# A change to a kernel

A Trainium2 kernel in raw Bass. Each change is traced through the code before it is run; then its result is given, and at the end why.

## The inputs

From the reference program:

~~~python
D_MODEL = 1024
BATCH = 1
SEQ = 1024
DEPTH = 1
DEC_BATCH = 8
DEC_SEQ = 1
PAST_LEN = 8192
PAGE_SIZE = 128
GLA_HEADS = 4
GLA_DK = 64
GLA_DV = 128
GLA_LOWRANK = 16
GLA_TAU = 16.0
GLA_CHUNK = 64
GLA_QK = GLA_HEADS * GLA_DK
GLA_V = GLA_HEADS * GLA_DV
ML_HEADS = 4
ML_D = 128
ML_CHUNK = 64
ML_W = ML_HEADS * ML_D
S5_GROUP = 16
S5_GROUPS = 32
S5_P = 64
S5_WIDTH = S5_GROUP * S5_GROUPS
MEM_LEN = 256
X_HEADS = 4
X_DH = D_MODEL // X_HEADS
D_FF = 2816
CONV_W = 3
EPS = 1e-6
NEG_BIG = -1e30
IN_SPLIT_SIZES = (GLA_QK, GLA_QK, GLA_V, GLA_V, GLA_LOWRANK,
                  ML_W, ML_W, ML_W, ML_W, ML_HEADS, ML_HEADS,
                  S5_WIDTH, D_MODEL, D_MODEL, D_MODEL)
W_IN_COLS = sum(IN_SPLIT_SIZES)
kernel_name = 'hybrid_gla_mlstm_s5_decoder_step'
~~~

The reference program's inputs, by name, type and shape:

~~~text
x_prompt: float32 [1, 1024, 1024]
x_sample: float32 [8, 1, 1024]
mem_prompt: float32 [1, 256, 1024]
cache_mem_k: float32 [1, 8, 256, 4, 256]
cache_mem_v: float32 [1, 8, 256, 4, 256]
state_gla: float32 [1, 8, 4, 64, 128]
state_mlstm_c: float32 [1, 8, 4, 128, 128]
state_mlstm_n: float32 [1, 8, 4, 128]
state_mlstm_m: float32 [1, 8, 4]
state_s5_re: float32 [1, 8, 32, 64]
state_s5_im: float32 [1, 8, 32, 64]
state_ffn_conv: float32 [1, 8, 2, 5632]
norm_mix: float32 [1, 1024]
w_in: float32 [1, 1024, 7192]
w_gla_alpha: float32 [1, 16, 256]
b_gla_alpha: float32 [1, 256]
gla_head_norm: float32 [1, 512]
b_mlstm_i: float32 [1, 4]
b_mlstm_f: float32 [1, 4]
mlstm_head_norm: float32 [1, 512]
s5_lam_re: float32 [1, 32, 64]
s5_lam_im: float32 [1, 32, 64]
s5_log_dt: float32 [1, 32]
s5_b_re: float32 [1, 32, 64, 16]
s5_b_im: float32 [1, 32, 64, 16]
s5_c_re: float32 [1, 32, 16, 64]
s5_c_im: float32 [1, 32, 16, 64]
s5_d: float32 [1, 512]
s5_w_glu: float32 [1, 512, 512]
w_branch_a: float32 [1, 512, 1024]
w_branch_b: float32 [1, 512, 1024]
w_branch_c: float32 [1, 512, 1024]
w_out: float32 [1, 1024, 1024]
norm_cross: float32 [1, 1024]
norm_mem: float32 [1, 1024]
w_cq: float32 [1, 1024, 1024]
w_ck: float32 [1, 1024, 1024]
w_cv: float32 [1, 1024, 1024]
w_co: float32 [1, 1024, 1024]
norm_ffn: float32 [1, 1024]
w_ffn_up: float32 [1, 1024, 5632]
ffn_conv_w: float32 [1, 3, 5632]
ffn_conv_b: float32 [1, 5632]
w_ffn_down: float32 [1, 2816, 1024]
norm_final: float32 [1024]
~~~

## The kernel

This version passes the check below. Parts that the changes do not touch are left out, as marked.

~~~python
import concourse.bass as bass
from concourse import mybir
from contextlib import ExitStack
import math
import numpy as np
F32 = mybir.dt.float32
F32R = mybir.dt.float32r
U8 = mybir.dt.uint8
ACT = mybir.ActivationFunctionType
ALU = mybir.AluOpType
AX = mybir.AxisListType
D = 1024
# ... lines 13 to 27 left out
SL_ZC = 21
SL_MQ, SL_GLU, SL_MV = 25, 33, 35
SL_GQ, SL_GKV = 39, 41
SL_MO = 47
SL_Z = 51
# ... lines 33 to 39 left out
GR_GLU = 15
# ... lines 41 to 69 left out
FILL_SLAB = [n for first, count in ((SL_ZC, 4), (SL_MQ, 8), (SL_GQ, 8), (SL_Z, 20)) for n in range(first, first + count)]
FILL_SCALE = [1.0] * 4 + [128.0 ** -0.5] * 4 + [1.0] * 4 + [64.0 ** -0.5] * 2 + [1.0] * 26
FILLED = len(FILL_SLAB)
# ... lines 73 to 89 left out
def program(nc, I, O):
    ctx = ExitStack()
    with ctx:
# ... lines 93 to 97 left out
        ps = ctx.enter_context(nc.psum_tensor("ps", [128, 8, 512], F32))
# ... lines 99 to 118 left out
        GAIN = SC[:, 0:40].rearrange("p (a b) -> p a b", b=8)
# ... lines 120 to 122 left out
        NRM = cst("NRM", [128, 16])
# ... lines 124 to 128 left out
        def acc(slot):
            return ps[:, 3 * slot:3 * slot + 3, 0:TG]
        def t3(ap):
            return ap.rearrange("p (a b) -> p a b", b=TG)
# ... lines 133 to 141 left out
        act_step, dve_step = sem("act_step"), sem("dve_step")
# ... lines 143 to 146 left out
        def sp_weights(sp):
# ... lines 148 to 158 left out
            first = FILL_SLAB[-1] + 5
            for j in range(first):
                if j - 4 in FILL_SLAB:
                    g = FILL_SLAB.index(j - 4)
                    sp.wait_ge(fl_free, g + 1)
                    sp.dma_start(I["spill"][g], staged(g)).then_inc(fl_stored, 16)
                slab(j)
                if j - 4 in FILL_SLAB:
                    for q in range(4):
                        if FILL_SLAB.index(j - 4) + 1 == filled(f"s{q}a") // KT:
                            toeplitz(q)
            assert (N_SLABS - first) % 2 == 0 and first % 2 == 1
            with sp.Fori(0, (N_SLABS - first) // 2) as i:
                for s in range(2):
                    sp.wait_ge(w_lo, i * 2 + s + first - 1)
                    src = I["wslabs"][bass.ds(i * 2 + s + first, 1)].rearrange("a p k m -> (a p) k m")
                    sp.dma_start(WRAW[:, (s + 1) % 2], src).then_inc(w_loaded[(s + 1) % 2], 16)
        def act_hi(act, n, slot, loaded, done):
            act.wait_ge(w_loaded[slot], loaded)
            if done is not None:
                act.wait_ge(acc_ready, done)
            nc.scalar.activation(WH[:, slot], WRAW[:, slot], ACT.Copy).then_inc(w_hi, 1)
        def dve_lo(dve, n, slot):
            dve.wait_ge(w_hi, n + 1)
            nc.vector.tensor_tensor(WL[:, slot], WRAW[:, slot], WH[:, slot].bitcast(F32),
                                    ALU.subtract).then_inc(w_lo, 1)
        def split_step(pe, out, slot, xh, xl, w, k, nk):
            for t in range(len(out)):
                pe.matmul(out[t], WH[:, slot, w, :], xh(k, t), start=(k == 0), stop=False)
                pe.matmul(out[t], WH[:, slot, w, :], xl(k, t), start=False, stop=False)
            for t in range(len(out)):
                last = pe.matmul(out[t], WL[:, slot, w, :], xh(k, t), start=False, stop=(k == nk - 1))
            return last
        def split_product(pe, out, slot, xh, xl, k0, nk, step=1):
            for k in range(nk):
                last = split_step(pe, out, slot, xh, xl, k0 + k * step, k, nk)
            return last
        def xh_cols(k, t):
            return XH[:, k, t * TG:(t + 1) * TG]
        def xl_cols(k, t):
            return XL[:, k, t * TG:(t + 1) * TG]
        def banks(slot):
            return [ps[:, 3 * slot + t, 0:TG] for t in range(NTG)]
        fl_ready, fl_free, fl_stored = sem("fl_ready"), sem("fl_free"), sem("fl_stored")
        def staged(g):
            return (STAGE if g < 12 else STAGE2)[:, :]
        def filled(point):
            return sum(k for p, k in FILL[:FILL_AT[point] + 1])
        def fill_bank(g):
            return (g + 1) % 2 if g < 4 else 0
        def pe_fill(pe, point):
            done = filled(point)
            for f in range(done - FILL[FILL_AT[point]][1], done):
                g, k = divmod(f, KT)
                if k == 0:
                    pe.wait_ge(w_lo, FILL_SLAB[g] + 1)
                    if g < 2:
                        evacuated(pe, G_SU + 3 + g)
                    else:
                        pe.wait_ge(fl_free, g if g >= 4 else g - 1)
                last = split_step(pe, banks(fill_bank(g)), FILL_SLAB[g] % 2, xh_cols, xl_cols, k, k, KT)
                if k == KT - 1:
# ... lines 221 to 234 stand in the diff
        def pe_project(pe, n0, g0, count, xh=None, xl=None):
            xh, xl = xh or xh_cols, xl or xl_cols
            def one(n, free, slot, gslot):
                pe.wait_ge(w_lo, n + 1)
                pe.wait_ge(acc_free[gslot], free)
                split_product(pe, banks(gslot), slot, xh, xl, 0, KT).then_inc(acc_ready, 1)
            if count > 1:
                with pe.Fori(0, count // 2) as i:
                    for s in range(2):
                        one(i * 2 + (n0 + s), i + (g0 + s) // 2, (n0 + s) % 2, (g0 + s) % 2)
            if count % 2:
                one(n0 + count - 1, (g0 + count - 1) // 2, (n0 + count - 1) % 2, (g0 + count - 1) % 2)
        def act_project(act, n0, g0, count, dst, z0, scale=1.0):
            def one(n, g, slot, gslot, z, half):
                act.wait_ge(acc_ready, g + 1)
                nc.scalar.activation(t3(dst[:, bass.ts(z, N)]), acc(gslot), ACT.Copy,
                                     scale=scale).then_inc(acc_free[gslot], 1)
                act_hi(act, n + 2, slot, half, None)
            if count > 1:
                with act.Fori(0, count // 2) as i:
                    for s in range(2):
                        one(i * 2 + (n0 + s), i * 2 + (g0 + s), (n0 + s) % 2, (g0 + s) % 2,
                            i * 2 + (z0 + s), i * 16 + 16 * ((n0 + s) // 2 + 2))
            if count % 2:
                c = count - 1
                one(n0 + c, g0 + c, (n0 + c) % 2, (g0 + c) % 2, z0 + c, 16 * ((n0 + c) // 2 + 2))
        def dve_project(dve, n0, count):
            if count > 1:
                with dve.Fori(0, count // 2) as i:
                    for s in range(2):
                        dve_lo(dve, i * 2 + (n0 + s + 2), (n0 + s) % 2)
            if count % 2:
                dve_lo(dve, n0 + count + 1, (n0 + count - 1) % 2)
        def pe_start(pe, n0, g0, ks, xl):
            for s in range(2):
                n, g = n0 + s, g0 + s
                pe.wait_ge(w_lo, n + 1)
                pe.wait_ge(acc_free[g % 2], g // 2)
                for k in range(KT):
                    if s == 0:
                        pe.wait_ge(xl_ready, KT * ks + k + 1)
                    last = split_step(pe, banks(g % 2), n % 2, xh_cols, xl, k, k, KT)
                last.then_inc(acc_ready, 1)
        def pe_first(pe, n0, g0, ks):
            order = [(s, k) for s in range(2) for k in range(2)] + [(s, k) for k in range(2, KT) for s in range(2)]
            for s, k in order:
                if k == 0:
                    pe.wait_ge(w_lo, n0 + s + 1)
                    pe.wait_ge(acc_free[(g0 + s) % 2], (g0 + s) // 2)
                if s == 0:
                    pe.wait_ge(xl_ready, KT * ks + k + 1)
                last = split_step(pe, banks((g0 + s) % 2), (n0 + s) % 2, xh_cols, xl_cols, k, k, KT)
                if k == KT - 1:
                    last.then_inc(acc_ready, 1)
        SS = GT
# ... lines 290 to 301 left out
        def act_round(act, k, hi, width, tiles):
            for kt in tiles:
                act.wait_ge(xn_ready, KT * k + kt + 1)
                nc.scalar.activation(hi[:, kt, :], TMP[:, kt % 2, 0:width], ACT.Copy).then_inc(xh_ready, 1)
# ... lines 306 to 316 left out
        def dve_rest(dve, k, kt, width, hi, lo):
            dve.wait_ge(xh_ready, KT * k + kt + 1)
            nc.vector.tensor_tensor(lo[:, kt, :], TMP[:, kt % 2, 0:width], hi[:, kt, :].bitcast(F32),
# ... lines 320 to 346 left out
        def act_mem(act):
            def raised(k):
                nc.scalar.activation(MEMH[:, k, :], MEMT[:, k, :], ACT.Copy, scale=GAIN[:, 1, k:k + 1]).then_inc(xh_ready, 1)
# ... lines 350 to 355 left out
            def hi(n, ready=None, step=None):
                if ready is not None:
                    act.wait_ge(acc_ready, ready)
                if step is not None:
                    act.wait_ge(v_step, step)
                act_hi(act, None, n % 2, 16 * (n // 2 + 1), None)
            def values_out(f):
                for mt in range(2):
                    last = nc.scalar.activation(MEMV[:, mt, 512 * f:512 * f + 512], ps[:, 2 + 2 * f + mt, :], ACT.Copy,
                                                scale=NRM[:, 12 + mt:13 + mt])
# ... lines 366 to 369 left out
            hi(0)
# ... lines 371 to 374 left out
            hi(1)
# ... lines 376 to 378 left out
            hi(2, 1)
            for k in range(4, KT):
                square(k)
            hi(3, 2)
# ... lines 383 to 385 left out
            nc.scalar.activation(W(3), W(5), ACT.Sin, scale=0.5).then_inc(s5_exp, 1)
            act.wait_ge(norm_pe, 1)
            nc.scalar.activation(NRM[:, 12:14], ps[:, 6, 0:2], ACT.Sqrt, bias=EPSC, scale=1.0 / D).then_inc(norm_act, 1)
            hi(4, 3)
            act.wait_ge(norm_pe, 2)
            nc.scalar.activation(RB[:, 0:MEM], ps[:, 7, 0:MEM], ACT.Copy).then_inc(norm_act, 1)
            for n in range(5, 10):
                hi(n, n - 1)
                square_x(n - 5)
            for n in range(10, 13):
                hi(n, None, n - 9)
                square_x(n - 5)
            hi(13, 9)
            values_out(0)
            hi(14, None, 4)
            act.wait_ge(norm_pe, 3)
            nc.scalar.activation(NRM[:, 0:9], ps[:, 6, 0:9], ACT.Sqrt, bias=EPSC, scale=1.0 / D).then_inc(norm_act, 1)
            hi(15, None, 5)
            act.wait_ge(norm_pe, 4)
            nc.scalar.activation(t3(RB[:, :]), acc(0), ACT.Copy).then_inc(norm_act, 1)
            hi(16, None, 6)
            act_round(act, 1, XH, N, range(0, 1))
            hi(17, 10)
# ... lines 409 to 535 left out
        SU = area("SU", [128, 4 * N], 0)
        SUT = SU[:, :].rearrange("p (q n) -> p q n", n=N)
# ... lines 538 to 582 left out
        s5_scan, s5_h, s5_done = sem("s5_scan"), sem("s5_h"), sem("s5_done")
        s5_hn = sem("s5_hn")
        s5_pe = sem("s5_pe")
# ... lines 586 to 704 left out
        def pool_s5(pool, st):
# ... lines 706 to 708 left out
            pool.wait_ge(s5_done, 4)
            pool.dma_start(O["s5_state"], SOUT[:]).then_inc(s5_stored, 16)
            pool.wait_ge(fl_stored, 16 * 12)
            pool.wait_ge(s5_stored, 16)
            pool.dma_start(M0[:, :], I["m0"]).then_inc(ml_in, 16)
            pool.dma_start(NS[:, :, :], I["n0"]).then_inc(ml_in, 16)
        def act_s5(act):
            act_fill(act, "w")
            for q in range(4):
                act.wait_ge(s5_pe, s5_at("tok", q + 1))
                if q:
                    act.wait_ge(s5_pe, s5_at("yt", q))
                for k in range(2):
                    nc.scalar.activation(UG[:, :, 4 * k:4 * k + 4, :].rearrange("p g j c -> p j g c"),
                                         ps[:, 3 + k, :].rearrange("p (j g c) -> p j g c", j=4, c=16),
                                         ACT.Copy).then_inc(s5_act, 1)
                if q:
                    act.wait_ge(s5_pe, s5_at("y", q))
                else:
                    act.wait_ge(s5_zero, 3)
                    act.wait_ge(s5_tables, 1)
                nc.scalar.activation(HST[:, :, 1:128], W(17)[:, 8 * q:8 * q + 8].unsqueeze(2).to_broadcast([128, 8, 127]),
                                     ACT.Copy).then_inc(s5_act, 1)
                act_fill(act, f"s{q}a")
                act.wait_ge(s5_pe, s5_at("gk", q + 1))
                nc.scalar.activation(GK[:, :], ps[:, 7, 0:128], ACT.Copy).then_inc(s5_act, 1)
                act.wait_ge(s5_pe, s5_at("u", q + 1))
                if q:
                    act.wait_ge(s5_pe, s5_at("y", q))
                nc.scalar.activation(U[:, :, :].rearrange("p j f -> p (j f)").rearrange("p (a b) -> p a b", b=512),
                                     ps[:, 3:5, :], ACT.Copy).then_inc(s5_act, 1)
                if q:
                    act.wait_ge(s5_pe, s5_at("ss", q))
                nc.scalar.activation(BT1[:, :, :].rearrange("p j f -> p (j f)").rearrange("p (a b) -> p a b", b=512),
                                     ps[:, 5:7, :], ACT.Copy).then_inc(s5_act, 1)
                act_fill(act, f"s{q}b")
                act.wait_ge(s5_pe, s5_at("st", q + 1))
                if q:
                    act.wait_ge(s5_pe, s5_at("su", q))
                nc.scalar.activation(USS[:, :, 7, :], ps[0:8, 7, 128:256].rearrange("p (g c) -> p g c", c=16), ACT.Copy).then_inc(s5_act, 1)
                act_fill(act, f"s{q}c")
                act.wait_ge(s5_pe, s5_at("su", q + 1))
                nc.scalar.activation(US[:, :, :].rearrange("p g b -> p (g b)"), ps[:, 7, 256:320],
                                     ACT.Copy).then_inc(s5_act, 1)
                act.wait_ge(s5_scan, q + 1)
                for h in range(2):
                    nc.scalar.activation(ps[64 * h:64 * h + 64, 5:7, :],
                                         EP[64 - 64 * h:128 - 64 * h, :, :].rearrange("p (a g) n -> p a (g n)", a=2),
                                         ACT.Copy, scale=2.0 * h - 1.0).then_inc(s5_act, 1)
                act_fill(act, f"s{q}d")
                if q:
                    act.wait_ge(s5_done, q)
                    nc.scalar.activation(SUT[:, q - 1, :], SUT[:, q - 1, :], ACT.Gelu_apprx_tanh).then_inc(glu_in, 1)
                act.wait_ge(s5_pe, s5_at("y", q + 1))
                for h in range(2):
                    nc.scalar.activation(
# ... lines 765 to 770 stand in the diff
                    act_fill(act, f"s{q}g")
        def dve_s5(dve, st):
            L = st.link
            tt = lambda o_, a, b_, op: L(nc.vector.tensor_tensor(o_, a, b_, op))
            M, AD, SU_ = ALU.mult, ALU.add, ALU.subtract
            nc.vector.memset(TT[:, :, :], 0.0).then_inc(s5_zero, 1)
            nc.vector.memset(HST[:, :, 0:1], 0.0).then_inc(s5_zero, 1)
            dve.wait_ge(s5_zero, 3)
            dve_fill(dve, "w")
            for q in range(4):
                gs = slice(8 * q, 8 * q + 8)
                rc, rs = RC[q % 2], RS[q % 2]
                dve_fill(dve, f"s{q}a")
                dve.wait_ge(s5_tables, q + 1)
                dve_fill(dve, f"s{q}b")
                dve.wait_ge(s5_pe, s5_at("s", q + 1))
                r4 = lambda x: x.rearrange("p (a g) n -> p a g n", a=2)
                part = lambda x, h: x[64 * h:64 * h + 64]
                bu = ps[:, 3:5, :].rearrange("p a (g n) -> p a g n", n=128)
                tt(r4(T4[:, 0]), bu, r4(rc[:, :, :]), M)
                for h in range(2):
                    tt(part(r4(T4[:, 1]), h), part(bu, 1 - h), part(r4(rs[:, :, :]), 1 - h), M)
                L(nc.vector.scalar_tensor_tensor(out=T4[:, 0], in0=T4[:, 1], scalar=SGN, in1=T4[:, 0], op0=M, op1=AD))
                dve.wait_ge(s5_act, s5_out("decay", q + 1))
                flat = lambda x: x.rearrange("p g n -> p (g n)")
                nc.vector.tensor_tensor_scan(flat(EP[:, :, :]), flat(HST[:, :, :]), flat(T4[:, 0]), 0.0,
                                             ALU.mult, ALU.add).then_inc(s5_scan, 1)
                dve.wait_ge(s5_scan, q + 1)
                dve_fill(dve, f"s{q}c")
                tt(T4[:, 0], EP[:, :, :], rc[:, :, :], M)
                dve.wait_ge(s5_act, s5_out("swap", q + 1))
                tt(r4(T4[:, 1]), ps[:, 5:7, :].rearrange("p a (g n) -> p a g n", n=128), r4(rs[:, :, :]), M)
                if q:
                    dve.wait_ge(s5_pe, s5_at("y", q))
                nc.vector.tensor_tensor(HST[:, :, 1:128], T4[:, 0, :, 0:127], T4[:, 1, :, 0:127], AD).then_inc(s5_h, 1)
                dve.wait_ge(s5_h, q + 1)
                tt(SOUT[:, gs, 0], T4[:, 0, :, 127], T4[:, 1, :, 127], AD)
                dve_fill(dve, f"s{q}d")
                dve.wait_ge(s5_pe, s5_at("ss", q + 1))
                sh8 = [128, 8, 8]
                h0, ih0 = H0[:, 0, gs, :], H0[:, 1, gs, :]
                a_r = PW[:, 0, gs, 1:2].to_broadcast(sh8)
                a_i = PW[:, 1, gs, 1:2].to_broadcast(sh8)
                t8, t8b = T4[:, 0, 0, 0:64].rearrange("p (g b) -> p g b", b=8), T4[:, 1, 0, 0:64].rearrange("p (g b) -> p g b", b=8)
                tt(t8, h0, a_r, M)
                tt(t8b, ih0, a_i, M)
                tt(t8, t8, t8b, AD)
                nc.vector.tensor_tensor(HN[:, :, :], t8, ps[:, 7, 320:384].rearrange("p (g b) -> p g b", b=8), AD).then_inc(s5_hn, 1)
# ... lines 819 to 824 stand in the diff
                    L(nc.vector.scalar_tensor_tensor(out=v, in0=v, scalar=S5D[:, q:q + 1],
                                                     in1=ps[:, 5 + k, :].rearrange("p (t n) -> p t n", n=128),
                                                     op0=M, op1=AD))
                dve.wait_ge(s5_pe, s5_at("yst", q + 1))
                v = SUT[:, q, T:N]
                nc.vector.scalar_tensor_tensor(out=v, in0=v, scalar=S5D[:, q:q + 1], in1=ps[:, 7, 0:8],
                                               op0=M, op1=AD).then_inc(s5_done, 1)
                if q < 3:
                    dve_fill(dve, f"s{q}g")
        def pe_s5(pe):
            pe_fill(pe, "w")
            pe.wait_ge(fl_free, 3)
            for q in range(4):
                su = SUT[:, q, 0:T].rearrange("p (n j) -> p j n", j=8)
                for j in range(8):
                    last = pe.transpose(ps[:, 3 + j // 4, (j % 4) * 128:(j % 4) * 128 + 128], su[:, j, :], IDENT)
                last.then_inc(s5_pe, 1)
                pe_fill(pe, f"s{q}a")
                pe.wait_ge(s5_tables, q + 1)
                if q:
                    pe.wait_ge(s5_done, q)
                for g in range(8):
                    last = pe.transpose(ps[:, 5 + g // 4, (g % 4) * 128:(g % 4) * 128 + 128],
                                        XP[:, g, :, :].rearrange("p j c -> p (j c)"), IDENT)
                last.then_inc(s5_pe, 1)
                for g in range(8):
                    last = pe.matmul(ps[:, 7, 16 * g:16 * g + 16], XP[:, g, :, :].rearrange("p j c -> p (j c)"),
                                     OT[q % 2][:, g, 0, :], start=True, stop=True)
                last.then_inc(s5_pe, 1)
                pe.wait_ge(s5_act, s5_out("tok", q + 1))
                for g in range(8):
                    last = pe.transpose(ps[:, 3 + g // 4, (g % 4) * 128:(g % 4) * 128 + 128],
                                        USU[:, g, :], IDENT)
                last.then_inc(s5_pe, 1)
                pe_fill(pe, f"s{q}b")
                pe.wait_ge(s5_act, s5_out("u", q + 1))
                pe.wait_ge(s5_act, s5_out("bt", q + 1))
                for g in range(8):
                    c = slice((g % 4) * 128, (g % 4) * 128 + 128)
                    last = pe.matmul(ps[:, 3 + g // 4, c], BT1[:, g, :], U[:, g, :], start=True, stop=True)
                last.then_inc(s5_pe, 1)
                pe.transpose(ps[0:8, 7, 128:256], SUT[:, q, T:N], IDENT).then_inc(s5_pe, 1)
                pe_fill(pe, f"s{q}c")
                pe.wait_ge(s5_act, s5_out("st", q + 1))
                for g in range(8):
                    last = pe.transpose(ps[:, 7, 256 + g * 8:264 + g * 8], USS[:, g, :, :].rearrange("p j c -> p (j c)"), IDENT[0:8, 0:8])
                last.then_inc(s5_pe, 1)
                pe_fill(pe, f"s{q}d")
                pe.wait_ge(s5_h, q + 1)
                pe.wait_ge(s5_act, s5_out("su", q + 1))
                for g in range(8):
                    last = pe.matmul(ps[:, 7, 320 + g * 8:328 + g * 8], BT1[:, g, :], US[:, g, :], start=True, stop=True)
                last.then_inc(s5_pe, 1)
                pe.wait_ge(tt_in, 128 * (q + 1))
                for g in range(8):
                    c = slice((g % 4) * 128, (g % 4) * 128 + 128)
                    pe.matmul(ps[:, 3 + g // 4, c], U[:, g, :], TT[:, :, 16 * g:16 * g + 16], start=True, stop=False)
                    last = pe.matmul(ps[:, 3 + g // 4, c], HST[:, g, 0:128],
                                     OT[q % 2][:, g, 1:9, :].rearrange("p t c -> p (t c)"), start=False, stop=True)
                last.then_inc(s5_pe, 1)
                pe_fill(pe, f"s{q}f")
                pe.wait_ge(s5_act, s5_out("y", q + 1))
                for t in range(8):
                    last = pe.transpose(ps[:, 5 + t // 4, (t % 4) * 128:(t % 4) * 128 + 128], USU[:, t, :], IDENT)
                last.then_inc(s5_pe, 1)
                pe.wait_ge(s5_hn, q + 1)
                for g in range(8):
                    last = pe.matmul(ps[0:8, 7, 384 + g * 16:400 + g * 16], HN[:, g, :], OT[q % 2][:, g, 0, :],
                                     start=True, stop=True)
                last.then_inc(s5_pe, 1)
                pe_fill(pe, f"s{q}g")
                pe.wait_ge(s5_act, s5_out("ys", q + 1))
                pe.transpose(ps[:, 7, 0:8], USS2[:, :], IDENT[0:8, 0:8]).then_inc(s5_pe, 1)
        SUH, SUL = area("SUH", [128, 4, N], 4 * N, F32R), area("SUL", [128, 4, N], 8 * N, F32R)
# ... lines 899 to 905 stand in the diff
                                  lambda k, t: SUL[:, k, t * TG:(t + 1) * TG], 4 * (m % 2) + k, k, 4)
# ... lines 907 to 913 stand in the diff
            pe.wait_ge(w_lo, SL_GLU + 2)
            for m in range(2, 4):
                pe.wait_ge(acc_free[(GR_GLU + m) % 2], (GR_GLU + m) // 2)
# ... lines 917 to 934 stand in the diff
                    act.wait_ge(glu_out, m - 1)
# ... lines 936 to 948 stand in the diff
                dve.wait_ge(glu_sig, m + 1)
                dve.sem_inc(acc_free[(GR_GLU + m) % 2], 1)
                nc.vector.tensor_tensor(SUT[:, m, :], SUT[:, m, :], TMP[:, m % 2, :], ALU.mult).then_inc(glu_out, 1)
                if m % 2:
                    dve_lo(dve, SL_GLU + m // 2 + 2, (SL_GLU + m // 2) % 2)
        def pool_glu(pool):
            pool.wait_ge(acc_ready, GR_GLU + 4)
            pool.dma_start(MKT, I["spill"][8:12].rearrange("h p n -> p h n")).then_inc(mk_in, 16)
        def pool_store_yc(pool):
            pool.wait_ge(glu_out, 4)
            pool.dma_start(I["yc"], SUT).then_inc(yc_stored, 16)
            pool.wait_ge(yc_stored, 16)
            pool.dma_start(MQT, I["spill"][4:8].rearrange("h p n -> p h n")).then_inc(mq_in, 16)
        hn_sq, hn_sum, hn_rms, hn_done = sem("hn_sq"), sem("hn_sum"), sem("hn_rms"), sem("hn_done")
        def act_headnorm_square(act, tiles):
            nc.scalar.activation(TMP[:, 0, 0:4 * B].rearrange("p (h b) -> p h b", b=B), tiles[:, :, T:N],
                                 ACT.Square).then_inc(hn_sq, 1)
        def act_headnorm_root(act, k):
            act.wait_ge(hn_sum, k + 1)
            nc.scalar.activation(RB[:, 0:4 * B], ps[:, 6, 0:4 * B], ACT.Sqrt, bias=EPSC, scale=1.0 / 128).then_inc(hn_rms, 1)
        def pe_headnorm(pe, k):
            pe.wait_ge(hn_sq, k + 1)
            pe.matmul(ps[:, 6, 0:4 * B], ONES, TMP[:, 0, 0:4 * B], start=True, stop=True).then_inc(hn_sum, 1)
        def dve_headnorm(dve, st, k, tiles, gain):
            dve.wait_ge(hn_rms, k + 1)
            st.link(nc.vector.reciprocal(RB[:, 0:4 * B], RB[:, 0:4 * B]))
            for h in range(4):
                o_ = tiles[:, h, T:N]
                nc.vector.scalar_tensor_tensor(out=o_, in0=o_, scalar=gain[:, h:h + 1], in1=RB[:, B * h:B * h + B],
                                               op0=ALU.mult, op1=ALU.mult).then_inc(hn_done, 1)
            dve.wait_ge(hn_done, 4 * k + 4)
        MQ = area("MQ", [128, 4 * N], 0)
        MK = area("MKV", [128, 8 * N], 4 * N)
        MQT = MQ[:, :].rearrange("p (h n) -> p h n", n=N)
        MKT = MK[:, 0:4 * N].rearrange("p (h n) -> p h n", n=N)
        MVT = MK[:, 4 * N:8 * N].rearrange("p (h n) -> p h n", n=N)
        pos[0] = 12 * N
        V1 = nxt("V1", [128, NCH, 129])
        KE = nxt("KE", [128, NCH, 128])
        ST = nxt("ST", [128, NCH, 128])
        QA = nxt("QA", [128, NCH, 128])
        pos[0] = max(pos[0], 18 * N + 48)
        CC = nxt("CC", [128, NCH + 1, 129])
        CS = nxt("CS", [128, B, 128])
        NS = nxt("NS", [128, 4, B])
        EB = nxt("EB", [128, 4, 8])
        BCOL = nxt("BCOL", [128, NCH, 4])
        ECOL, EMCOL = nxt("ECOL", [128, NCH, 4]), nxt("EMCOL", [128, NCH, 4])
        DEN = nxt("DEN", [128, 3, NCH])
        KSW, VSW = nxt("KSW", [128, 128]), nxt("VSW", [128, 128])
        FOURTH = nxt("FOURTH", [128, 4])
        QN, RS8 = nxt("QN", [128, B]), nxt("RS8", [128, B])
        KST = nxt("KST", [128, 128])
        VD = nxt("VD", [128, 4, 128])
        MOUT = nxt("MOUT", [4, 9])
# ... lines 1004 to 1028 left out
        def pool_mlstm(pool):
# ... lines 1030 to 1038 left out
            pool.wait_ge(fl_stored, 16 * 20)
# ... lines 1040 to 1045 left out
        def act_mlstm(act, st):
            act.wait_ge(ml_x, 1)
            st.link(nc.scalar.activation(R[3][:, :], R[3][:, :], ACT.Exp, scale=-1.0))
# ... lines 1049 to 1052 left out
            nc.scalar.activation(R[4][:, 0:T], R[4][:, 0:T], ACT.Exp, scale=-1.0).then_inc(ml_rows, 1)
# ... lines 1054 to 1057 left out
            nc.scalar.activation(ROWS[96:100, T:N], R8[2][:, :], ACT.Exp, scale=-1.0).then_inc(ml_rows, 1)
# ... lines 1059 to 1061 left out
            for h in range(4):
# ... lines 1063 to 1068 left out
                act_fill(act, f"m{h}a")
# ... lines 1070 to 1076 left out
                act_fill(act, f"m{h}b")
                act_fill(act, f"m{h}c")
# ... lines 1079 to 1083 left out
                act_fill(act, f"m{h}d")
                act.wait_ge(ml_dve, ml_did("ms", h + 1))
                nc.scalar.activation(DEN[:, 2, :], DEN[:, 1, :], ACT.Sqrt, bias=EPSC, scale=1.0 / 128).then_inc(ml_rt, 1)
                act_fill(act, f"m{h}e")
                act.wait_ge(ml_pe, ml_at("ot", h + 1))
                nc.scalar.activation(MQT[:, h, 0:T].rearrange("p (c i) -> p c i", i=128), two(5), ACT.Copy,
                                     scale=MLN[:, h:h + 1]).then_inc(ml_on, 1)
                act_fill(act, f"m{h}f")
# ... lines 1092 to 1101 left out
        def dve_mlstm(dve, st):
# ... lines 1103 to 1155 left out
            for h in range(4):
# ... lines 1157 to 1159 left out
                dve_fill(dve, f"m{h}a")
# ... lines 1161 to 1163 left out
                dve_fill(dve, f"m{h}b")
# ... lines 1165 to 1182 left out
                dve_fill(dve, f"m{h}c")
# ... lines 1184 to 1196 left out
                dve_fill(dve, f"m{h}d")
# ... lines 1198 to 1207 left out
                dve_fill(dve, f"m{h}e")
                dve_fill(dve, f"m{h}f")
# ... lines 1210 to 1290 left out
        def gated(m0_g, sl, base_m, func, tiles):
            def act_part(act, m):
# ... lines 1293 to 1296 left out
                nc.scalar.activation(t3(TMP[:, m % 2, :]), acc(g % 2), func).then_inc(ml_gate, 1)
                act_hi(act, n + 2, n % 2, 16 * (n // 2 + 2), None)
            def dve_part(dve, m):
                dve.wait_ge(ml_gate, base_m + m + 1)
                dve.sem_inc(acc_free[(m0_g + m) % 2], 1)
                nc.vector.tensor_tensor(tiles[:, m, :], tiles[:, m, :], TMP[:, m % 2, :], ALU.mult).then_inc(ml_y, 1)
# ... lines 1303 to 1353 left out
        def act_gla_decay(act, st):
            act.wait_ge(ml_dve, ml_did("qn", 4))
            for hp in range(2):
                act.wait_ge(gl_a, hp + 1)
                nc.scalar.activation(t3(AX_[:, hp, :]), acc(hp), ACT.Identity, bias=BALPHA[:, hp:hp + 1]).then_inc(gl_x, 1)
            act_headnorm_square(act, MQT)
            act_headnorm_root(act, 0)
            for hp in range(2):
                act.wait_ge(gl_abs, hp + 1)
                st.link(nc.scalar.activation(LX[:, hp, :], LX[:, hp, :], ACT.Exp, scale=-1.0))
# ... lines 1364 to 1366 left out
        def act_gla(act, st):
# ... lines 1368 to 1374 left out
            for hp in range(2):
# ... lines 1376 to 1379 left out
                act_fill(act, f"g{hp}a")
                act.wait_ge(gl_tr, 2 * hp + 2)
                nc.scalar.activation(KD[:, :, :], two(3), ACT.Copy).then_inc(gl_kdt, 1)
                act_fill(act, f"g{hp}b")
                act_fill(act, f"g{hp}c")
                act_fill(act, f"g{hp}d")
                for l in range(1, LEVELS):
# ... lines 1387 to 1391 left out
                    act_fill(act, f"g{hp}{l - 1}")
                act.wait_ge(gl_p, LEVELS * hp + LEVELS)
                nc.scalar.activation(QT[:, :], GB[:, hp, 0:T], ACT.Exp).then_inc(gl_qe, 1)
                act_fill(act, f"g{hp}{LEVELS - 1}")
# ... lines 1396 to 1398 left out
                nc.scalar.activation(GMS[:, :], GMS[:, :], ACT.Sqrt, bias=EPSC, scale=1.0 / 128).then_inc(gl_rt, 1)
                act_fill(act, f"g{hp}o")
                act.wait_ge(gl_ot, hp + 1)
                for h2 in range(2):
                    nc.scalar.activation(GVT[:, 2 * hp + h2, 0:T].rearrange("p (c i) -> p c i", i=128),
                                         two(3 + 2 * h2), ACT.Copy, scale=GLAN[:, 2 * hp + h2:2 * hp + h2 + 1]).then_inc(gl_oo, 1)
# ... lines 1405 to 1412 left out
                act_fill(act, f"g{hp}t")
# ... lines 1414 to 1435 left out
        def dve_gla(dve, st):
# ... lines 1437 to 1469 left out
            for hp in range(2):
# ... lines 1471 to 1481 left out
                dve_fill(dve, f"g{hp}a")
                if hp == 0:
                    sample_rows(1)
                dve_fill(dve, f"g{hp}b")
# ... lines 1486 to 1492 left out
                dve_fill(dve, f"g{hp}c")
# ... lines 1494 to 1505 left out
                dve_fill(dve, f"g{hp}d")
                for l in range(LEVELS):
# ... lines 1508 to 1525 left out
                    if l + 1 < LEVELS:
                        dve_fill(dve, f"g{hp}{l}")
                dve.wait_ge(gl_qe, hp + 1)
                nc.vector.tensor_tensor(QT[:, :], QT[:, :], GQT[:, hp, 0:T], M).then_inc(gl_qe2, 1)
                dve_fill(dve, f"g{hp}{LEVELS - 1}")
# ... lines 1531 to 1536 left out
                dve_fill(dve, f"g{hp}o")
                if hp == 0:
                    start(1)
                dve_fill(dve, f"g{hp}t")
        def pe_gla_decay(pe):
            pe.wait_ge(fl_free, 20)
# ... lines 1543 to 1642 left out
        def pool_gates(pool):
            pool.wait_ge(fl_stored, 16 * FILLED)
# ... lines 1645 to 1673 left out
        def act_gates(act):
# ... lines 1675 to 1677 left out
            for b in range(3):
                for p in range(4):
# ... lines 1680 to 1695 left out
                    act_hi(act, n + 2, n % 2, 16 * (n // 2 + 2), None)
# ... lines 1697 to 1703 left out
        def dve_gates(dve):
            dve.wait_ge(gl_out, 64)
            for b in range(3):
                for p in range(4):
                    n, g = SL_GATE + 4 * b + p, G_GATE + 8 * b + 2 * p
                    for s in range(2):
# ... lines 1710 to 1712 left out
                        nc.vector.tensor_tensor(t3(tmp if b else mg), t3(tmp), acc(slot), ALU.mult).then_inc(acc_free[slot], 1)
# ... lines 1714 to 1748 left out
        def act_next(act, n0, g0, k, ks, gain):
            for m in range(KT):
                g = g0 + m
                act.wait_ge(acc_free[g % 2], g // 2 + 1)
                nc.scalar.activation(next_hi(m), XR[:, m, :], ACT.Copy,
                                     scale=GAIN[:, gain, m:m + 1]).then_inc(xh_ready, 1)
                act_hi(act, None, (n0 + m) % 2, 16 * ((n0 + m) // 2 + 2), None)
                act_square(act, 9 * k + m - 1, None, XR[:, m, :], m % 2, N)
        def dve_next(dve, st, n0, g0, k, ks, gain, rest=None):
            st.link(nc.vector.memset(SS[:, :], 0.0))
            for m in range(KT):
# ... lines 1760 to 1764 left out
                nc.vector.tensor_tensor(t3(x), t3(x), acc(g % 2), ALU.add).then_inc(acc_free[g % 2], 1)
# ... lines 1766 to 1796 left out
        def act_entry(act, k):
            act.wait_ge(norm_pe, 2 * k + 1)
            nc.scalar.activation(NRM[:, 0:9], ps[:, 6, 0:9], ACT.Sqrt, bias=EPSC, scale=1.0 / D).then_inc(norm_act, 1)
# ... lines 1800 to 1854 left out
        def pe_cross(pe):
# ... lines 1856 to 1905 left out
            for t in range(8):
# ... lines 1907 to 1915 left out
                elif t == MID:
# ... lines 1917 to 1945 left out
        def act_cross(act, st):
            act_entry(act, 2)
            with act.Fori(0, KT // 2) as i:
                for s in range(2):
                    act.wait_ge(acc_ready, i * 2 + (G_CQ + s + 1))
                    act_hi(act, None, (SL_CQ + s) % 2, i * 16 + 16 * ((SL_CQ + s) // 2 + 2), None)
# ... lines 1952 to 2000 left out
        def dve_cross(dve, st):
# ... lines 2002 to 2006 left out
            with dve.Fori(0, KT // 2) as i:
                for s in range(2):
                    g = G_CQ + s
                    dve.wait_ge(acc_ready, i * 2 + (g + 1))
                    nc.vector.scalar_tensor_tensor(out=t3(QXF[:, bass.ts(i * 2 + s, N)]), in0=acc(g % 2),
                                                   scalar=256.0 ** -0.5, in1=t3(RB[:, :]), op0=ALU.mult,
# ... lines 2013 to 2128 left out
        def act_end_root(act, t):
            act.wait_ge(norm_pe, 8 + 2 * t + 1)
            nc.scalar.activation(NRM[:, 0:3], ps[:, 6, 0:3], ACT.Sqrt, bias=EPSC, scale=1.0 / D).then_inc(norm_act, 1)
        def act_end_diag(act, t):
            act.wait_ge(norm_tail, 2 + t + 1)
            for j, width in enumerate((128, 128, TG - 256)):
                c = t * TG + 128 * j
                last = nc.scalar.activation(SS[:, c:c + width], IDENT[:, 128 - width:128], ACT.Copy, scale=NRM[:, j:j + 1])
# ... lines 2137 to 2140 left out
        def act_ffn(act, st):
# ... lines 2142 to 2148 left out
            def up(i, n, g, tile, buf, per_n, per_g, per_t, whole):
                for k in range(4):
                    act.wait_ge(acc_ready, i * per_g + (g + k + 1))
                    act_hi(act, None, (n + k) % 2, i * (8 * per_n) + 16 * ((n + k) // 2 + 2), None)
# ... lines 2153 to 2155 left out
            def down(i, n, g, tile, buf, per_n, per_g, per_t):
                silu(i, tile, 3, per_t)
                act.wait_ge(acc_ready, i * per_g + (g + 4))
                act_hi(act, None, n % 2, i * (8 * per_n) + 16 * (n // 2 + 2), None)
                product_hi(i, tile, 3, buf, per_t)
                act.wait_ge(acc_ready, i * per_g + (g + 8))
                act_hi(act, None, (n + 1) % 2, i * (8 * per_n) + 16 * ((n + 1) // 2 + 2), None)
# ... lines 2163 to 2185 left out
        def dve_ffn(dve, st):
# ... lines 2187 to 2224 left out
            def up(i, n, g, tile, c2, buf, per_n, per_g, per_t, whole):
                for k in range(4):
                    dve.wait_ge(acc_ready, i * per_g + (g + k + 1))
                    dve.wait_ge(u_slots, i * per_t + (tile + k + 1))
                    nc.vector.tensor_tensor(t3(UB[:, k % 2, 2:N + 2]), acc((g + k) % 2), t3(RB[:, :]),
# ... lines 2230 to 2239 left out
            def down(i, n, g, tile, c2, buf, per_n, per_g, per_t):
                for m in range(8):
# ... lines 2242 to 2244 left out
                    nc.vector.tensor_tensor(t3(x), t3(x), acc(gg % 2), AD).then_inc(acc_free[gg % 2], 1)
                    if m == 0:
                        conv_now(i, c2, 3, per_t)
                    elif m == 1:
                        conv_one_back(i, c2, 3, per_t)
                    elif m == 2:
                        conv_two_back(i, c2, 3, per_t)
                    elif m == 3:
                        dve_lo(dve, i * per_n + (n + 2), n % 2)
                    elif m == 4:
                        product(i, tile, 3, per_t)
                    elif m == 5:
# ... lines 2257 to 2273 left out
            def scale(t, m):
# ... lines 2275 to 2290 left out
            for i in range(KT * NTG):
# ... lines 2292 to 2297 left out
                if t == NTG - 1:
                    scale(0, m)
            scale(1, 0)
            root_inverse(NTG - 1)
            for m in range(1, KT):
                scale(1, m)
            for m in range(KT):
                scale(2, m)
        def pool_end(pool):
            for i in range(2 * KT, KT * NTG):
                t, m = divmod(i, KT)
                pool.wait_ge(sq_ready, KT * 4 + i + 1)
                if m == 0:
                    nc.gpsimd.tensor_copy(SS[:, third(t)], SQ[:, i % 4, :]).then_inc(end_sum, 1)
                else:
                    pool.wait_ge(end_sum, m)
                    nc.gpsimd.tensor_tensor(SS[:, third(t)], SS[:, third(t)], SQ[:, i % 4, :], ALU.add).then_inc(end_sum, 1)
        def sp_final(sp):
            for t in range(NTG):
                for k in range(0, KT, 2):
                    sp.wait_ge(xn_ready, KT * 2 + KT * t + k + 2)
                    sp.dma_start(O["y"][:, k:k + 2, third(t)], XR[:, k:k + 2, third(t)]).then_inc(y_stored, 16)
            sp.wait_ge(y_stored, 16 * 4 * NTG)
        @block.sync
        def _(sp):
            sp_weights(sp)
            sp_final(sp)
        @block.gpsimd
        def _(pool):
            st = Steps(pool, pool_step)
            pool_load_first(pool)
            pool_s5_prepare(pool, st)
            pool_s5_tables(pool, st, 0)
            pool_s5(pool, st)
            pool_glu(pool)
            pool_store_yc(pool)
            pool_mlstm(pool)
            pool_store_yb(pool)
            pool_gla(pool)
            pool_gates(pool)
            pool_cross(pool)
            pool_ffn(pool)
        @block.scalar
        def _(act):
            st = Steps(act, act_step)
            act_load_first(act)
            act_mem(act)
            act_store_mem(act)
            act_mix_in(act)
            act_s5(act)
            act_glu(act)
            act_mlstm(act, st)
            act_gla_decay(act, st)
            act_gla(act, st)
            act_gr(act)
            act_gates(act)
            act_out(act)
            act_cross(act, st)
            act_ffn(act, st)
        @block.vector
        def _(dve):
            st = Steps(dve, dve_step)
# ... lines 2360 to 2366 stand in the diff
            dve_gla_decay(dve, st)
            dve_gla(dve, st)
            dve_headnorm(dve, st, 1, GVT, GLAN)
            dve_gr(dve)
            dve_gates(dve)
            dve_out(dve, st)
            dve_cross(dve, st)
            dve_ffn(dve, st)
        @block.tensor
        def _(pe):
            pe_mem(pe)
            pe_mix_in(pe)
            pe_s5(pe)
            pe_glu(pe)
            pe_mlstm(pe)
            pe_gla_decay(pe)
            pe_gla(pe)
            pe.wait_ge(gl_oso, 2)
            pe_headnorm(pe, 1)
            pe.wait_ge(gl_oo, 4)
            pe_project(pe, SL_GR, G_GR, 1)
            pe.wait_ge(fl_free, FILLED)
            pe_project(pe, SL_GR + 1, G_GR + 1, 3)
            pe_gates(pe)
            pe_out(pe)
            pe_cross(pe)
            pe_ffn(pe)
def lay_out(x):
    f = {k: np.asarray(v) for k, v in x.items()}
    z = np.zeros
    a = {}
    toks = np.concatenate([f["x_prompt"][0], f["x_sample"][:, 0]], 0)
    def feat(m):
        return m.T.reshape(KT, 128, -1).transpose(1, 0, 2)
    a["xT"] = feat(toks)
    a["memT"] = feat(f["mem_prompt"][0])
    def slabs(w):
        return w.reshape(KT, 128, -1, 128).transpose(2, 1, 0, 3)
    def wide_slabs(w):
        return w.reshape(4, 2, 128, 2, 4, 128).transpose(3, 0, 2, 1, 4, 5).reshape(8, 128, 8, 128)
    w_in = f["w_in"][0]
    sizes = (256, 256, 512, 512, 16, 512, 512, 512, 512, 4, 4, 512, D, D, D)
    names = ("gq", "gk", "gv", "gr", "ga", "mq", "mk", "mv", "mo", "mi", "mf", "su", "za", "zb", "zc")
    cut, pos_ = {}, 0
    for n_, s_ in zip(names, sizes):
        cut[n_] = w_in[:, pos_:pos_ + s_]
        pos_ += s_
    special = z((D, 128), np.float32)
    special[:, 0:16], special[:, 32:36], special[:, 64:68] = cut["ga"], cut["mi"], cut["mf"]
    def half(w):
        return w.reshape(4, 128, -1, 128).transpose(2, 1, 0, 3)
    glu = half(f["s5_w_glu"][0])
    glu = np.stack([np.concatenate([glu[m], glu[m + 1]], 1) for m in (0, 2)])
    gate = []
    for w_ in ("w_branch_c", "w_branch_b", "w_branch_a"):
# ... lines 2422 to 2491 left out
    I = {k: nc.dram_tensor(f"in_{k}", v.shape, mybir.dt.from_np(v.dtype), kind="ExternalInput").ap()
         for k, v in arrays.items()}
    O = {k: nc.dram_tensor(f"out_{k}", s, F32, kind="ExternalOutput").ap() for k, s in _OUT.items()}
    for k in ("yb", "yc"):
        I[k] = nc.dram_tensor(f"scratch_{k}", (128, 4, N), F32, kind="Internal").ap()
# ... lines 2497 to 2524 left out
    I, O = tensors(nc, arrays)
# ... lines 2526 to 2528 left out
~~~

## The check

Each version is built for the chip and then run in the instruction-level simulator with its race detector on. The run must end, and the outputs must be finite and agree with the reference within bounds. A version can fail by a data race, a semaphore race, a deadlock, NaN or inf, wrong values, a read of memory that it has not written, or a refusal by the build. The simulator fills memory that was never written with NaN and refuses most reads of bytes that still belong to an earlier tile.

## Change 1, to the kernel above

~~~diff
--- before.py
+++ after.py
@@ -221,14 +221,18 @@
                     last.then_inc(fl_ready, 1)
         def groups_in(point):
             return range((filled(point) - FILL[FILL_AT[point]][1]) // KT, filled(point) // KT)
+        def act_fill_out(act, g):
+            act.wait_ge(fl_ready, g + 1)
+            if g:
+                act.wait_ge(fl_stored, 16 * g)
+            nc.scalar.activation(t3(staged(g)), acc(fill_bank(g)), ACT.Copy, scale=FILL_SCALE[g]).then_inc(fl_free, 1)
+        def act_fill_hi(act, g):
+            n = FILL_SLAB[g]
+            act_hi(act, n + 2, n % 2, 16 * (n // 2 + 2), None)
         def act_fill(act, point):
             for g in groups_in(point):
-                n = FILL_SLAB[g]
-                act.wait_ge(fl_ready, g + 1)
-                if g:
-                    act.wait_ge(fl_stored, 16 * g)
-                nc.scalar.activation(t3(staged(g)), acc(fill_bank(g)), ACT.Copy, scale=FILL_SCALE[g]).then_inc(fl_free, 1)
-                act_hi(act, n + 2, n % 2, 16 * (n // 2 + 2), None)
+                act_fill_out(act, g)
+                act_fill_hi(act, g)
         def dve_fill(dve, point):
             for g in groups_in(point):
                 dve_lo(dve, FILL_SLAB[g] + 2, FILL_SLAB[g] % 2)
@@ -765,6 +769,8 @@
                         USU[:, :, h * 64:h * 64 + 64].rearrange("p t (g c) -> p g t c", c=16),
                         ps[:, 3 + h, :].rearrange("p (g t c) -> p g t c", g=4, c=16), ACT.Copy).then_inc(s5_act, 1)
                 act_fill(act, f"s{q}f")
+                if q == 3:
+                    act_glu_hi(act, range(3))
                 act.wait_ge(s5_pe, s5_at("ys", q + 1))
                 nc.scalar.activation(USS2[:, :], ps[0:8, 7, 384:512], ACT.Copy).then_inc(s5_act, 1)
                 if q < 3:
@@ -819,6 +825,8 @@
                 dve.wait_ge(s5_hn, q + 1)
                 L(nc.vector.tensor_copy(SOUT[:, gs, 1:9], HN[:, :, :]))
                 dve_fill(dve, f"s{q}f")
+                if q == 3:
+                    dve_glu_lo(dve, range(1))
                 dve.wait_ge(s5_pe, s5_at("yt", q + 1))
                 for k in range(2):
                     v = SUT[:, q, 0:T].rearrange("p (n t) -> p t n", t=8)[:, 4 * k:4 * k + 4, :]
@@ -899,7 +907,6 @@
         glu_in, glu_sig, glu_out, yc_stored = sem("glu_in"), sem("glu_sig"), sem("glu_out"), sem("yc_stored")
         glu_hi, glu_lo = sem("glu_hi"), sem("glu_lo")
         def pe_glu(pe):
-            pe.wait_ge(fl_free, 12)
             def step(m, k):
                 return split_step(pe, banks((GR_GLU + m) % 2), (SL_GLU + m // 2) % 2,
                                   lambda k, t: SUH[:, k, t * TG:(t + 1) * TG],
@@ -907,7 +914,11 @@
             pe.wait_ge(w_lo, SL_GLU + 1)
             for k in range(4):
                 pe.wait_ge(glu_lo, k + 1)
-                for m in range(2):
+                for m in ((1, 0) if k < 3 else (0, 1)):
+                    if k == 0 and m == 1:
+                        pe.wait_ge(fl_free, 12)
+                    elif k == 0:
+                        pe.wait_ge(s5_done, 4)
                     last = step(m, k)
                     if k == 3:
                         last.then_inc(acc_ready, 1)
@@ -917,18 +928,18 @@
                 for k in range(4):
                     last = step(m, k)
                 last.then_inc(acc_ready, 1)
+        def act_glu_hi(act, tiles):
+            act.wait_ge(s5_hn, 4)
+            for q in tiles:
+                act.wait_ge(glu_in, q + 1)
+                nc.scalar.activation(SUH[:, q, :], SUT[:, q, :], ACT.Copy).then_inc(glu_hi, 1)
         def act_glu(act):
-            def hi(q):
-                nc.scalar.activation(SUH[:, q, :], SUT[:, q, :], ACT.Copy).then_inc(glu_hi, 1)
+            g, = groups_in("s3g")
+            act_fill_out(act, g)
             act.wait_ge(s5_done, 4)
-            act.wait_ge(glu_in, 3)
-            hi(0)
-            act_fill(act, "s3g")
-            hi(1)
-            hi(2)
             nc.scalar.activation(SUT[:, 3, :], SUT[:, 3, :], ACT.Gelu_apprx_tanh).then_inc(glu_in, 1)
-            act.wait_ge(glu_in, 4)
-            hi(3)
+            act_glu_hi(act, range(3, 4))
+            act_fill_hi(act, g)
             for m in range(4):
                 act.wait_ge(acc_ready, GR_GLU + m + 1)
                 if m >= 2:
@@ -936,13 +947,11 @@
                 nc.scalar.activation(t3(TMP[:, m % 2, :]), acc((GR_GLU + m) % 2), ACT.Sigmoid).then_inc(glu_sig, 1)
                 if m % 2:
                     act_hi(act, None, (SL_GLU + m // 2) % 2, 16 * ((SL_GLU + m // 2) // 2 + 2), None)
-        def dve_glu_lo(dve):
-            for q in range(4):
+        def dve_glu_lo(dve, tiles):
+            for q in tiles:
                 dve.wait_ge(glu_hi, q + 1)
                 nc.vector.tensor_tensor(SUL[:, q, :], SUT[:, q, :], SUH[:, q, :].bitcast(F32),
                                         ALU.subtract).then_inc(glu_lo, 1)
-                if q == 0:
-                    dve_fill(dve, "s3g")
         def dve_glu(dve):
             dve.wait_ge(glu_in, 4)
             for m in range(4):
@@ -2360,7 +2369,8 @@
             dve_mem(dve, st)
             dve_mix_in(dve, st)
             dve_s5(dve, st)
-            dve_glu_lo(dve)
+            dve_glu_lo(dve, range(1, 4))
+            dve_fill(dve, "s3g")
             dve_mlstm_rows(dve, st)
             dve_glu(dve)
             dve_mlstm(dve, st)
~~~

### Trace

1. Hunks in order.
 - `act_fill` is split into `act_fill_out` (PSUM to stage, `fl_free`) and `act_fill_hi` (`WH`, `w_hi`).
 - `act_s5` at q = 3 gains `act_glu_hi(act, range(3))`, which writes `SUH[0..2]`.
 - `dve_s5` at q = 3 gains `dve_glu_lo(dve, range(1))`, which writes `SUL[0]`.
 - `pe_glu` loses its leading `fl_free` wait, reorders m, and gains `fl_free` 12 and `s5_done` 4 at k = 0.
 - `act_glu` drains the fill first, then does the gelu of tile 3, `SUH[3]`, and the high part.
 - `dve_glu_lo` takes a range and loses its inner `dve_fill`; the block runs range(1, 4), then `dve_fill(dve, "s3g")`.

2. Split fill. `act_fill` still calls out then hi with the same g, so the other points emit the same instructions. The slab numbers are: g 0..3 are 21..24, g 4..11 are 25..32, g 12 starts at 39. The removed `pe.wait_ge(fl_free, 12)` right after the s5 fills indicates that "s3g" ends group 11. `FILL` itself is left out, so whether `g, =` finds exactly one group cannot be read directly. For g = 11, n = 32, the high part is slab 34 in slot 0 with loaded count 16 * 18 = 288; even slabs 0..34 number 18, so the count agrees.

3. Can ACT stall in the new q = 3 block? It waits `s5_hn` 4. DVE increments that after `s5_pe` "ss", before `dve_fill` "s3f". It then waits `glu_in` 1, 2, 3; those come from the gelu lines at q = 1, 2, 3 for tiles 0, 1, 2, earlier on ACT. All are reachable. The read of `SUT[:, q, :]` after its gelu is covered by that completion wait, not merely by queue order.

4. Can DVE stall? `dve_glu_lo(range(1))` waits `glu_hi` 1, which ACT gives after `act_fill` "s3f". If a group ended there, that ACT fill would need `fl_ready` from PE's "s3f", for which PE would need low parts made by DVE two groups earlier. PE's "s3f" stands before its wait for `s5_out("y")`, and ACT posts "y" before its own "s3f". No edge leads back to DVE's new wait. DVE then proceeds to `s5_at("yt")`, which PE supplies after "y".

5. End of the s5 stage. ACT waits "ys" 4, copies `USS2`, and enters `act_glu`. PE increments "ys" after the `HN` matmuls and then runs `pe_fill` "s3g"; group 11 itself needs, at its k = 0, `w_lo` 33 (slab 32, from group 9's DVE fill) and `fl_free` 11. ACT's `act_fill_out(11)` waits `fl_ready` 12 and `fl_stored` 176. SP stores group 10 at j = 35, after `fl_free` 11; its earlier slab 34, by the pattern visible in the SP loop, asks `w_lo` 33. Nothing there needs slab 34's high part. PE then makes the final transpose after `s5_out("ys")`, and DVE posts `s5_done` 4.

6. After `s5_done` 4 ACT runs the gelu (`glu_in` 4), `SUH[3]` (`glu_hi` 4), then slab 34's high part (`w_hi` 35). DVE runs `SUL[1..3]` on `glu_hi` 2, 3, 4 and then `dve_lo(34)` on `w_hi` 35. The DVE order matches ACT's: no cycle. `WH[0]` is overwritten only after `fl_ready` 12, so PE has finished slab 32. `WL[0]` follows through `w_hi` 35.

7. `pe_glu` banks, with GR_GLU = 15. m = 1 gives (15 + 1) % 2 = 0, banks 0..2; m = 0 gives slot 1, banks 3..5. Group 11 fills slot 0. Could m = 1 run into ACT's drain of banks 0..2? `if k == 0 and m == 1: pe.wait_ge(fl_free, 12)` orders it. Could m = 0 run into DVE's read of `ps[:, 5 + k, :]`? `elif k == 0: pe.wait_ge(s5_done, 4)` orders it, because the linked reads precede the final DVE instruction. ACT's reads of banks 3 and 4 finished before PE passed `s5_out("y")`. The PSUM page's bank rule is met.

8. Accumulation trips. k = 0: m = 1 then 0; k = 1 and 2 the same; k = 3: m = 0 then 1. Each m owns its three banks, so the start at k = 0 in one clears no bits of the other, in line with the Trainium skill's PSUM page. At k = 3 `acc_ready` rises to 16 for m = 0 and 17 for m = 1; `act.wait_ge(acc_ready, GR_GLU + m + 1)` reads the matching slot. `glu_lo` k + 1 guards each operand pair; `glu_lo` 1 implies `SUH[0]`, since the subtract read it after `glu_hi` 1.

9. Slabs in the glu: 33 in slot 1 for m 0 and 1, guarded by `w_lo` 34, whose low part comes with group 10. m = 2, 3 use slab 34 behind `w_lo` 35, now produced by DVE after `SUL[3]`. PE's k loop for m 0, 1 needs `glu_lo` 4, which DVE posts before that, and `fl_free` 12 and `s5_done` 4, which come earlier. No cycle.

10. Early writes into the arena. `SUH` covers words 4N to 8N and `SUL` 8N to 12N; the buffers sharing those words are declared in omitted lines 538 to 582. What may still be in use when `SUH[0..2]` is written? `T4`, `H0`, `PW`, `EP`, `RC` and `RS` have their last reads by the HN sum, which `s5_hn` 4 covers. `U`, `TT`, `HST` and `BT1` are read by PE up to "y", which ACT awaited. `XP`, `GK`, `UG` and `US` are earlier still.

11. Still live then, among others: `USU` (PE's token transposes), `HN` and `OT[1]` (the last matmuls), `USS2`, `SOUT`. `SOUT` is not under `SUH` in the old order, since the old `SUH` write and Pool's `SOUT` DMA both followed only `s5_done` 4 with nothing ordering them, and that version is given as passing. For `USU`, `HN`, `OT[1]` and `USS2` the printed lines do not give addresses. A conflict with `SUH[0..2]` or `SUL[0]` would be a race; no printed line shows one. `SUH[3]` and `SUL[1..3]` are held until `s5_done` 4: ACT's wait covers `SUH[3]`, and the DVE stream places the others after the last yst read, by which time PE has finished every s5 read.

12. Does `SUL[0]` overwrite something DVE itself reads later? After it DVE reads `SUT`, `S5D` and PSUM, none of which is an arena temporary beyond SU's own span. Its earlier `T4` accesses are linked or covered by `s5_hn`, and `SOUT`'s copy of `HN` is linked.

13. Later users. `pool_glu` loads `MKT` over `SUH` after `acc_ready` GR_GLU + 4, so all glu matmuls are done; the spilled groups are covered by Pool's `fl_stored` 16 * 12. `USS2` and the stage keep their earlier waits. Operands are legal: ACT copies SBUF to an F32R tile and DVE subtracts SBUF tiles, the same forms as before.

14. Weighing: the semaphore order closes without a cycle, PSUM reuse is guarded, and the sums keep their terms. The riskiest access is the early `SUH[0..2]` and `SUL[0]` write into the shared arena, closed as far as printed by `act.wait_ge(s5_hn, 4)` after the "y" wait; the remaining doubt is a data race with `HN`, `OT` or `USU` if their hidden addresses lie there. The forecast is a pass.

Verdict before the run: it passes the check (chance of passing: 78 in 100).

### Result

The version passed the check. It also gave the right result on a Trainium2 chip.

## Why change 1 passed

A near version failed with a data race:

~~~text
PsumBankConflict: PSUM bank conflict (core 0): PE WRITE(ps) and the earlier DVE READ(ps) both use PSUM bank 5, partitions 0-31, and nothing orders them: the earlier instruction is DVE instruction #158 and engine PE is only synchronized with DVE instructions through #157.
[cut]
~~~

From that version to this one:

~~~diff
--- before.py
+++ after.py
@@ -915,7 +915,9 @@
             for k in range(4):
                 pe.wait_ge(glu_lo, k + 1)
-                for m in range(2):
-                    if k == 0 and m == (GR_GLU + 1) % 2:
+                for m in ((1, 0) if k < 3 else (0, 1)):
+                    if k == 0 and m == 1:
                         pe.wait_ge(fl_free, 12)
+                    elif k == 0:
+                        pe.wait_ge(s5_done, 4)
                     last = step(m, k)
                     if k == 3:
~~~

The easiest break is PSUM bank 5. With GR_GLU = 15, m = 0 uses slot 1, banks 3 to 5. At q = 3 DVE still reads `ps[:, 5 + k, :]`, so k = 0 reads bank 5. The change issues `dve_glu_lo(dve, range(1))` before those reads, so `glu_lo` 1 no longer says that they are done. Previously `act.wait_ge(s5_done, 4)` stood before the first `SUH` write, so `glu_lo` 1 implied it.

`pe.wait_ge(s5_done, 4)` before the first m = 0 product now orders them: the last DVE instruction of the stage raises it, after the bank reads.

The near version had m = 0 first, and added to the `w_lo` and `glu_lo` 1 waits only `pe.wait_ge(fl_free, 12)`. `fl_free` 12 comes from ACT's drain, which precedes ACT's own `s5_done` wait, so it orders none of these DVE reads. The message names a PE write and DVE read #158 on bank 5, with PE synchronized through #157. Likely #157 is the `SUL[0]` subtract behind `glu_lo` 1 and #158 the k = 0 `scalar_tensor_tensor`.

The rule is in the message and in the Trainium skill's PSUM page: two engines on one bank and quadrant need an order. Running m = 1 first, in banks 0 to 2, lets work start before that wait.

The trace in hindsight. The forecast was right. Step 7 decided it: it asked whether m = 0 could meet DVE's read of `ps[:, 5 + k, :]` and closed it with the `s5_done` wait, the very pair that the near version's message reports on bank 5. Step 2 inferred from the removed `fl_free` wait that "s3g" ends group 11, and left open whether it holds that group alone. Step 5 took slab 34's wait from the visible SP loop. Steps 10 and 11 left the addresses of `HN`, `OT`, `USU` and `USS2` open, because their declarations are left out. The pass settles, for the checker, that the early `SUH` and `SUL` writes race with none of them, and that the one-group unpacking builds. The chip run gave the right result.

To carry over. When work moves ahead of other instructions on its engine, recheck each wait on its semaphore for what it used to imply. Here `glu_lo` 1 stopped covering DVE's PSUM bank 5 reads, and `s5_done` 4 had to be waited for directly.
